# Retiming of the per-group side work (V transposes and copies, short convolution, log stage of the scores, squares and norm) among the matmul pieces, plus a zero-delay step in the task runner

A Trainium2 kernel in Tile, reviewed for correctness before it was run.

## The reference

~~~python
import math
import jax, jax.numpy as jnp
from jax import lax
import numpy as np
D_MODEL = 4096
BATCH = 1
SEQ = 256
DEPTH = 1
N_META = 16
ATTN_HEADS = 16
HEAD_DIM = 128
D_ATTN = ATTN_HEADS * HEAD_DIM
D_CONV = D_MODEL - D_ATTN
CONV_GROUPS = 16
CONV_WIDTH = 3
D_MIX = D_ATTN + D_CONV
D_IN = 4 * D_ATTN + 4 * D_CONV
Q_BLOCK = 128
EPS = 1e-6
kernel_name = "hymba_stickbreak_shortconv_hybrid"
def rmsnorm(x, g):
    xf = x.astype(jnp.float32)
    y = xf * lax.rsqrt(jnp.mean(xf * xf, axis=-1, keepdims=True) + EPS)
    return (y * g.astype(jnp.float32)).astype(x.dtype)
def group_rmsnorm(x, g, groups):
    shp = x.shape
    xf = x.astype(jnp.float32).reshape(shp[:-1] + (groups, shp[-1] // groups))
    y = xf * lax.rsqrt(jnp.mean(xf * xf, axis=-1, keepdims=True) + EPS)
    return (y.reshape(shp) * g.astype(jnp.float32)).astype(x.dtype)
def stick_breaking_attention(q, k, v):
    L = q.shape[2]
    scale = 1.0 / math.sqrt(HEAD_DIM)
    bounds = [(0, min(N_META, L))] + [(s, min(s + Q_BLOCK, L)) for s in range(N_META, L, Q_BLOCK)]
    outs = []
    for q0, q1 in bounds:
        qb = q[:, :, q0:q1].astype(jnp.float32)
        kb = k[:, :, :q1].astype(jnp.float32)
        vb = v[:, :, :q1].astype(jnp.float32)
        z = jnp.einsum('bhqd,bhkd->bhqk', qb, kb) * scale
        t_pos = jnp.arange(q0, q1)[:, None]
        s_pos = jnp.arange(q1)[None, :]
        mask = s_pos < t_pos
        log_beta = jax.nn.log_sigmoid(z)
        log_keep = jnp.where(mask, jax.nn.log_sigmoid(-z), 0.0)
        after = lax.cumsum(log_keep, axis=3, reverse=True) - log_keep
        a = jnp.where(mask, jnp.exp(log_beta + after), 0.0)
        outs.append(jnp.einsum('bhqk,bhkd->bhqd', a, vb))
    return jnp.concatenate(outs, axis=2).astype(v.dtype)
def short_conv(u, w):
    L = u.shape[1]
    up = jnp.pad(u, ((0, 0), (CONV_WIDTH - 1, 0), (0, 0)))
    y = up[:, 0:L] * w[0]
    for i in range(1, CONV_WIDTH):
        y = y + up[:, i:i + L] * w[i]
    return y
def hybrid_layer(x, norm_g, w_in, conv_w, attn_norm_g, conv_norm_g, w_out):
    B, L, _ = x.shape
    h = rmsnorm(x, norm_g)
    p = h @ w_in
    cuts = [D_ATTN, 2 * D_ATTN, 3 * D_ATTN, 4 * D_ATTN,
            4 * D_ATTN + D_CONV, 4 * D_ATTN + 2 * D_CONV, 4 * D_ATTN + 3 * D_CONV]
    q, k, v, g_attn, b_conv, c_conv, h_conv, z_conv = jnp.split(p, cuts, axis=-1)
    def heads(t):
        return t.reshape(B, L, ATTN_HEADS, HEAD_DIM).transpose(0, 2, 1, 3)
    o = stick_breaking_attention(heads(q), heads(k), heads(v))
    o = o.transpose(0, 2, 1, 3).reshape(B, L, D_ATTN)
    o = group_rmsnorm(o * jax.nn.silu(g_attn), attn_norm_g, ATTN_HEADS)
    y = b_conv * short_conv(c_conv * h_conv, conv_w)
    y = group_rmsnorm(y * jax.nn.silu(z_conv), conv_norm_g, CONV_GROUPS)
    return x + jnp.concatenate([o, y], axis=-1) @ w_out
def setup_inputs(seed: int = 0) -> dict:
    key = jax.random.key(seed)
    ks = jax.random.split(key, 10)
    f32 = jnp.float32
    x = jax.random.normal(ks[0], (BATCH, SEQ, D_MODEL), f32)
    meta_tokens = jax.random.normal(ks[1], (N_META, D_MODEL), f32)
    norm_g = 1.0 + 0.01 * jax.random.normal(ks[2], (DEPTH, D_MODEL), f32)
    w_in = jax.random.normal(ks[3], (DEPTH, D_MODEL, D_IN), f32) * (D_MODEL ** -0.5)
    conv_w = jax.random.normal(ks[4], (DEPTH, CONV_WIDTH, D_CONV), f32) * (CONV_WIDTH ** -0.5)
    attn_norm_g = 1.0 + 0.01 * jax.random.normal(ks[5], (DEPTH, D_ATTN), f32)
    conv_norm_g = 1.0 + 0.01 * jax.random.normal(ks[6], (DEPTH, D_CONV), f32)
    w_out = jax.random.normal(ks[7], (DEPTH, D_MIX, D_MODEL), f32) * (D_MIX ** -0.5)
    final_norm_g = 1.0 + 0.01 * jax.random.normal(ks[8], (D_MODEL,), f32)
    return {"x": x, "meta_tokens": meta_tokens, "norm_g": norm_g, "w_in": w_in,
            "conv_w": conv_w, "attn_norm_g": attn_norm_g, "conv_norm_g": conv_norm_g,
            "w_out": w_out, "final_norm_g": final_norm_g}
def reference(x, meta_tokens, norm_g, w_in, conv_w, attn_norm_g, conv_norm_g, w_out, final_norm_g):
    B = x.shape[0]
    meta = jnp.broadcast_to(meta_tokens.astype(x.dtype)[None], (B, N_META, D_MODEL))
    hs = jnp.concatenate([meta, x], axis=1)
    for l in range(DEPTH):
        hs = hybrid_layer(hs, norm_g[l], w_in[l], conv_w[l], attn_norm_g[l],
                          conv_norm_g[l], w_out[l])
    return rmsnorm(hs, final_norm_g)[:, N_META:]
_drawn_inputs = setup_inputs
def setup_inputs(seed=0):
    import zlib
    import numpy as np
    out = dict(_drawn_inputs(seed))
    spreads = {}
    factors = {'norm_g': 4.176, 'attn_norm_g': 8.0, 'conv_norm_g': 8.0, 'final_norm_g': 5.659}
    for name, (base, spread) in spreads.items():
        noise = np.random.default_rng([zlib.crc32(name.encode()), seed]).standard_normal(out[name].shape)
        drawn = base * np.exp(spread * noise) if base else spread * noise
        out[name] = __import__('jax').numpy.asarray(drawn.astype(out[name].dtype))
    for name, factor in factors.items():
        out[name] = (out[name] * factor).astype(out[name].dtype)
    return out
~~~

## The kernel before

This version passed the check below.

Parts that the change does not touch are left out, as marked.

~~~python
import math
from contextlib import ExitStack
import concourse.bass as bass
import concourse.tile as tile
from concourse import mybir
from concourse._compat import with_exitstack
F32 = mybir.dt.float32
F32R = mybir.dt.float32r
I32 = mybir.dt.int32
AF = mybir.ActivationFunctionType
ALU = mybir.AluOpType
AX = mybir.AxisListType
P = 128
D = 4096
KC = D // P
SEQ = 256
META = 16
L = SEQ + META
XROW = 320
HEADS = 16
UNITS = 32
UNITS_PER = 16
GROUPS = 8
EPS = 1e-6
ZW = 416
NEG = -1.0e30
SEED = float(0x5F1FFFF9)
NA = 2.38924456
NB = 0.703952253
RS = -0.375 * NB
WARM = 10
LOADS, SPLITS, RING = 7, 4, 6
HELD = (1, 4, 7, 10, 13)
LENT = (2, 0, 5, 3, 8, 6, 11, 9, 14, 12, 15)
SJ = (2, 0, 1, 5, 3, 4, 8, 6, 7, 11, 9, 10, 14, 12, 13, 15)
BARE = (10, 13)
OUT_ORDERS = (
# ... lines 38 to 42 left out
OUT_SJ = (8, 9, 10, 11, 12, 13)
MIXED = {(0, "A"): 1, (1, "B"): 2, (3, "A"): 3, (6, "B"): 4, (7, "B"): 6, (10, "A"): 5}
def hwid(g):
    return 384 if g == GROUPS + 3 else 512
def sevens(g):
    return OUT_SJ[1:3] if g == GROUPS else OUT_SJ if g > GROUPS else SJ if g else ()
def seven(g, j):
    return j in sevens(g)
def in_pieces():
    out, zone = [], []
    def pair(g, j):
        for q in "ABTU" if seven(g, j) else "AB":
            out.append((q, g, j))
    def block(u, b, kcs):
        for kc in kcs:
            out.append(("p", (u, b), kc))
    def blocks_of(g, pairs):
        return [(2 * g + u, b, kcs) for u, b in pairs for kcs in ((0, 1), (2, 3))]
    first = ((0, 0), (0, 1), (0, 2), (0, 3), (1, 0), (1, 1), (1, 2))
    last = ((1, 3),)
    for g in range(GROUPS):
        if g:
            for t in blocks_of(g - 1, last):
                block(*t)
        else:
            for j in range(KC // 2):
                pair(g, j)
                if 4 <= j < 13:
                    out.append(("x", j - 4))
        zone += [("R", g)] * (len(out) - len(zone))
        todo = blocks_of(g, first)
# ... lines 74 to 79 left out
        zone += [("S", g)] * (len(out) - len(zone))
    for i, t in enumerate(blocks_of(GROUPS - 1, last)):
        block(*t)
        if i:
            out.append(("m", 0))
    zone += [("Z", GROUPS - 1)] * (len(out) - len(zone))
    return out, zone
G0, CW0, AG0, CG0, NPAR = 0, 32, 80, 96, 112
@with_exitstack
def kernel_body(ctx, tc, xt, xin, xm, par, fg, w1, w2, out):
    nc = tc.nc
    const = ctx.enter_context(tc.tile_pool(name="const", bufs=1))
    wk = ctx.enter_context(tc.tile_pool(name="wk", bufs=1))
    wp = ctx.enter_context(tc.tile_pool(name="wp", bufs=4))
    wp.tile([P, 56], F32, name="pad_w", bufs=1)
    wk.tile([P, 46], F32, name="pad_wk")
    pp = ctx.enter_context(tc.tile_pool(name="pp", bufs=1, space=bass.MemoryType.PSUM))
    dp = ctx.enter_context(tc.tile_pool(name="dp", bufs=1, space=bass.MemoryType.DRAM))
# ... lines 98 to 100 left out
    def bank(nm, i=None):
        if i is None:
            i = free[0][turn[0] % len(free[0])]
            turn[0] += 1
        return pp.tile([P, 512], F32, tag=f"b{i}", name=nm)
    ones = wk.tile([P, P], F32, tag="zl0", name="ones")
# ... lines 107 to 110 left out
    pt = const.tile([P, NPAR], F32, name="pt")
# ... lines 112 to 114 left out
    for i, p in enumerate(pieces):
        if p[0] == "p":
            ends[p[1]] = i
        elif p[0] in "ABTU":
            top[p[1]] = i
        if p[0] == "p" and zone[i][0] == "S":
            fin[p[1][0] // 2] = i
    n1 = len(pieces)
    for g in range(GROUPS, GROUPS + 4):
        for at_, j in enumerate(OUT_ORDERS[g - GROUPS]):
            for q in "ABTU" if seven(g, j) else "AB":
                pieces.append((q, g, j))
                if g == GROUPS and (at_, q) in MIXED:
                    pieces.append(("m", MIXED[at_, q]))
                if g == GROUPS + 1 and (at_, q) == (4, "A"):
                    pieces.append(("k", 6))
        fin[g] = len(pieces) - 1
    for kc in range(8):
        pieces.append(("o", 8, kc))
    n = len(pieces)
    real = [i for i, p in enumerate(pieces) if p[0] in "ABTUpo"]
    nth = {i: sum(k < i for k in real) for i in range(n)}
    where, c1, c2 = {}, 0, 0
    for i, p in enumerate(pieces):
        if p[0] in "pAB" and i < n1:
            where[i] = w1[c1]
            c1 += 1
# ... lines 142 to 144 left out
    sumd = {j: dp.tile([P, 2, 4, P], F32, name=f"sumd{j}") for j in LENT}
    mixd = [dp.tile([P, 4, SEQ], F32, name=f"mixd{g}") for g in range(GROUPS - 1)]
    ident = const.tile([P, P], F32, name="ident")
# ... lines 148 to 150 left out
    eight = const.tile([P, META], F32, name="eight")
    nc.vector.memset(eight, 1.0)
    nc.gpsimd.affine_select(out=eight, in_=eight, pattern=[[-8, META]], compare_op=ALU.is_ge, fill=0.0,
                            base=0, channel_multiplier=1)
    nc.gpsimd.affine_select(out=eight, in_=eight, pattern=[[8, META]], compare_op=ALU.is_ge, fill=0.0,
                            base=7, channel_multiplier=-1)
    at = const.tile([P, 4 * P], F32, name="at")
    nc.vector.memset(at[:, :P], 0.0)
    a3 = const.tile([META, P], F32, name="a3")
    nc.vector.memset(a3, 0.0)
    zmask = const.tile([P, L], F32, name="zmask")
# ... lines 162 to 164 left out
    half = const.tile([P, 1], F32, name="half")
    nc.vector.memset(half, 0.5)
    rstd = const.tile([P, L], F32, name="rstd")
    rstd2 = const.tile([P, SEQ + 2], F32, name="rstd2")
    rt = const.tile([P, 2], F32, name="rt")
    rq = const.tile([P, 2], F32, name="rq")
    rt2 = const.tile([P, 2], F32, name="rt2")
    fac = const.tile([P, 8], F32, name="fac")
    sq9 = const.tile([P, 9], F32, name="sq9")
# ... lines 174 to 186 left out
    def small(nm):
        return [wk.tile([P, 8], F32, tag=f"sm{i}", name=f"{nm}{i}") for i in range(3)]
    xctx = ExitStack()
    xp = xctx.enter_context(tc.tile_pool(name="xp", bufs=1, side="right"))
    xs = [xp.tile([P, 4, 2, XROW], F32R, name=f"xs{j}") for j in range(8)]
    xp.tile([P, 40], F32, name="pad_x")
    sctx = ExitStack()
    sp = sctx.enter_context(tc.tile_pool(name="sp", bufs=1))
    S = {j: sp.tile([P, 2, 4, P], F32R, name=f"sum{j}") for j in HELD}
    xr = {}
    def load_x(j, parts=1):
        t = wk.tile([P, 2, L], F32, tag="cb0" if j % 2 else "cq", name=f"xr{j}")
# ... lines 199 to 202 left out
    def prep_x(j, parts=1):
        t = xr.pop(j)
        x = xs[j // 2][:, 2 * (j % 2):2 * (j % 2) + 2, :, :L]
        for i in range(2):
            g = pt[:, G0 + 2 * j + i:G0 + 2 * j + i + 1]
            if i or parts == 2:
                nc.vector.tensor_scalar(out=t[:, i, :], in0=t[:, i, :], scalar1=g, scalar2=None, op0=ALU.mult)
            else:
                nc.scalar.mul(out=t[:, i, :], in_=t[:, i, :], mul=g)
# ... lines 212 to 217 left out
        if j in HELD:
            token_sums(S[j], t[:, :, META:], j)
    def lent(j):
        return sp.tile([P, 2, 4, P], F32R, tag="lent", name=f"lent{j}", bufs=2)
    def late_sums(j):
        x = xs[j // 2][:, 2 * (j % 2):2 * (j % 2) + 2, :, META:L].bitcast(F32)
        t = wk.tile([P, 2, SEQ], F32, tag="cb1", name=f"xt{j}")
        nc.vector.tensor_tensor(out=t, in0=x[:, :, 0], in1=x[:, :, 1], op=ALU.add)
        d = lent(j)
        f = raw_sums(t, j)
        yield 3
        nc.scalar.copy(out=d[:, 0], in_=f)
        yield 1
        nc.vector.tensor_tensor(out=d[:, 1], in0=f, in1=d[:, 0].bitcast(F32), op=ALU.subtract)
        yield 1
        nc.sync.dma_start(out=sumd[j], in_=d.bitcast(F32))
    def kept_sums(d, t, j):
        f = raw_sums(t, f"o{j}", V)
        yield 1
        nc.scalar.copy(out=d[:, 0], in_=f)
        yield 1
        nc.vector.tensor_tensor(out=d[:, 1], in0=f, in1=d[:, 0].bitcast(F32), op=ALU.subtract)
    def raw_sums(t, j, v=nc.gpsimd):
        a11, a21 = t[:, 0, :P], t[:, 0, P:]
        a12, a22 = t[:, 1, :P], t[:, 1, P:]
        f = wk.tile([P, 4, P], F32, tag="u2", name=f"sf{j}", bufs=2)
# ... lines 244 to 253 left out
    def open_mix(g0):
        if g0 == 0:
            sctx.close()
        mixp = ctx.enter_context(tc.tile_pool(name=f"mixp{g0}", bufs=1))
        mixh.extend(mixp.tile([P, 4, SEQ], F32R, name=f"mixh{g}") for g in range(g0, g0 + 4))
        mixl.extend(mixp.tile([P, 4, SEQ], F32R, name=f"mixl{g}") for g in range(g0, g0 + 4))
    raws, splits, S2 = {}, {}, {}
    def load(i):
        p = pieces[i]
        if p[0] in "TU":
            return
        if p[:2] == ("A", 0) and p[2] > 0:
            load_x(p[2])
        if p[0] == "A" and 0 < p[1] < GROUPS and p[2] in LENT and seven(*p[1:]):
            S[p[2]] = lent(p[2])
            nc.sync.dma_start(out=S[p[2]].bitcast(F32), in_=sumd[p[2]])
        t = wp.tile([P, 1024], F32, tag="raw", name=f"raw{i}", bufs=5)
# ... lines 271 to 279 left out
        elif i < 2:
            for h in range(2):
                nc.sync.dma_start(out=t[:, 512 * h:512 * h + 512], in_=where[i][:, 512 * h:512 * h + 512])
                if i == 0 and h == 0:
                    nc.sync.dma_start(out=xr[0][:, 1:, :], in_=xt[:, 1:2, :])
        else:
# ... lines 286 to 288 left out
    def split(i):
# ... lines 290 to 298 left out
        if p[0] in "mk":
            t = raws.pop(i).rearrange("p (a b) -> p a b", a=4)
            if p[0] == "k":
                for q in range(2):
                    S2[12 + q] = wk.tile([P, 2, 4, P], F32R, tag="cb0" if q else "cq", name=f"osum{12 + q}")
# ... lines 304 to 307 left out
            for q in range(2):
                j = 2 * p[1] + q
                if j in OUT_SJ and j < 12:
                    S2[j] = fgs["pool"].tile([P, 2, 4, P], F32R, tag=f"keep{j - 8}", name=f"osum{j}")
                    later(now[0], kept_sums, S2[j], t[:, 2 * q:2 * q + 2], j)
            return lambda: nc.vector.tensor_tensor(out=lo, in0=t, in1=h.bitcast(F32), op=ALU.subtract)
        t = sums.pop(p) if p[0] in "TU" else raws.pop(i)
        two = p[0] in "AB" and seven(p[1], p[2])
        hw = hwid(p[1]) if p[0] in "ABTU" else 512
        w = hw if two and p[0] == "B" else 2 * hw
        if n - 8 <= i < n - RING:
            h, lo = (fgs["pool"].tile([P, 1024], F32R, tag=f"keep{2 * (i - n + 8) + q}", name=f"keep{i}_{q}")
                     for q in range(2))
        else:
            h = wp.tile([P, 1024], F32R, tag="wh", name=f"wh{i}", bufs=RING)
            lo = wp.tile([P, 1024], F32R, tag="wl", name=f"wl{i}", bufs=RING)
# ... lines 324 to 331 left out
        if parts == 2:
            return
        if two and p[0] == "A":
            sums[p] = t
        elif two:
            s = wp.tile([P, 1024], F32, tag="tt", name=f"t{i}", bufs=1)
# ... lines 338 to 351 left out
    psum = {}
    def mm_k(ps, b, k, h, lo):
        x = xs[k // 4][:, k % 4, :, :L]
        s = 0 if b < 2 else META - 2
        o = ps[:, s:L]
        nc.tensor.matmul(out=o, lhsT=h, rhs=x[:, 0, s:], start=k == 0, stop=False)
        nc.tensor.matmul(out=o, lhsT=h, rhs=x[:, 1, s:], start=False, stop=False)
# ... lines 359 to 369 left out
    USES = {"A": (P1, D12), "B": (D11,), "T": (P5, P7), "U": (D21, P6)}
    def works(i):
        _, g, j = pieces[i]
        lo_, hi_ = slice(0, hwid(g)), slice(hwid(g), 2 * hwid(g))
        def a(t, kk):
            k = 2 * j + kk
            if g >= GROUPS:
                return [m[k // 4][:, k % 4, t * P:(t + 1) * P] for m in (mixh, mixl)]
            return [xs[k // 4][:, k % 4, q, META + t * P:META + (t + 1) * P] for q in range(2)]
        if not seven(g, j):
            return {"A": ((D11, a(0, 0), lo_), (D21, a(1, 0), lo_), (D12, a(0, 1), hi_), (D22, a(1, 1), hi_)),
                    "B": ((D11, a(0, 1), lo_), (D21, a(1, 1), lo_), (D12, a(0, 0), hi_), (D22, a(1, 0), hi_))}
        def s(q):
            t = (S2 if g >= GROUPS else S)[j]
            return [t[:, 0, q - 1], t[:, 1, q - 1]]
        return {"A": ((D12, s(4), hi_), (P1, a(0, 0), lo_)), "B": ((D11, a(0, 1), lo_),),
# ... lines 386 to 406 left out
            mm_p(key, p[2], st, wh[:, c], wl[:, c])
    def block_bank(i):
        kind, g = zone[i]
        (u, b), d = pieces[i][1], 4 * (g % 2)
        if kind == "R":
            return d + 2
        if kind == "Z":
            return d
        return d + D22 if g else (4, 5, 6, 0, 1, 2, 4)[4 * u + b]
    def spare(i):
        kind, g = zone[i] if i < n1 else ("Z", GROUPS - 1)
        d = 4 * (g % 2)
        if kind == "R":
            return [d + 3, 7 - d] if g else [7]
        if kind == "Z":
            return [d + 3, d + 1, d + 2]
        return [d + D22] if g else [7]
    tasks, now = [], [0]
    def later(at, fn, *args):
        tasks.append((at, fn, args))
    def run_tasks(i):
        while True:
            ready = [t for t in tasks if t[0] <= i]
            if not ready:
                return
            t = min(ready, key=lambda t: t[0])
            tasks.remove(t)
            g = t[2] if t[1] is None else t[1](*t[2])
            if g is not None:
                k = next(g, None)
                if k is not None:
                    tasks.append((after(i, k), None, g))
    V, A, G, T = nc.vector, nc.scalar, nc.gpsimd, nc.tensor
    def finish_stats():
        sst = wk.tile([P, 8], F32, tag="sm3", name="sst")
        V.tensor_reduce(out=sst[:, 0:1], in_=sq9[:, 0:4], axis=AX.X, op=ALU.add)
        V.tensor_reduce(out=sst[:, 1:2], in_=sq9[:, 4:8], axis=AX.X, op=ALU.add)
        V.tensor_copy(out=sst[:, 2:3], in_=sq9[:, 8:9])
        rep = wk.tile([P, 3, P], F32, tag="u2", name="rep", bufs=2)
        for i in range(3):
            V.tensor_scalar(out=rep[:, i, :], in0=ones, scalar1=sst[:, i:i + 1], scalar2=None, op0=ALU.mult)
        ss = bank("ss_x")
        T.matmul(out=ss[:, :META], lhsT=rep[:, 2, :], rhs=eight, start=True, stop=True)
        T.matmul(out=ss[:, META:META + P], lhsT=rep[:, 0, :], rhs=ident, start=True, stop=True)
        T.matmul(out=ss[:, META + P:L], lhsT=rep[:, 1, :], rhs=ident, start=True, stop=True)
        x, y, t = (wk.tile([P, L], F32, tag=q, name=f"st{q}", bufs=2 if q == "u2" else 1) for q in ("u2", "zl0", "kT1"))
        u = rsqrt_raw(ss[:, :L], 32, EPS, x, y, t)
        V.tensor_scalar(out=rstd, in0=u, scalar1=RS, scalar2=None, op0=ALU.mult)
        V.tensor_tensor(out=rstd2, in0=rstd[:, META - 2:], in1=rstd[:, META - 2:], op=ALU.mult)
        u = rsqrt_raw(sst[:, :2], D, EPS, *(q[:, :2] for q in small("rt")))
        V.tensor_scalar(out=rt, in0=u, scalar1=RS, scalar2=None, op0=ALU.mult)
        V.tensor_scalar(out=rq, in0=rt, scalar1=1.0 / math.sqrt(P), scalar2=None, op0=ALU.mult)
        V.tensor_tensor(out=rt2, in0=rt, in1=rt, op=ALU.mult)
        for q in range(4):
            V.tensor_scalar(out=fac[:, 2 * q:2 * q + 2], in0=rt if q < 2 else rt2, scalar1=RS, scalar2=None,
                            op0=ALU.mult)
    def blocks(dst, src, n, i, engines):
        d = dst.rearrange("p (c x) -> p c x", c=n)
        s = src.rearrange("p (c x) -> p c x", c=n)
        for j in range(4):
            e = engines[(i + j) % len(engines)]
            e(out=d[32 * j:32 * j + 32, :, 32 * i:32 * i + 32], in_=s[32 * i:32 * i + 32, :, 32 * j:32 * j + 32])
    cy = {}
    def k_block(u, src):
        kt = wk.tile([P, L], F32, tag=f"kT{u % 2}", name=f"kT{u}")
        V.tensor_tensor(out=kt, in0=src, in1=rstd, op=ALU.mult)
        hd[u, "k"] = kt
    def v_block(u, src, at_, at2):
        vt = wk.tile([P, 448], F32, tag="zm", name=f"vt{u}")
        G.memset(vt[:, L:L + META], 0.0)
        V.tensor_tensor(out=vt[:, :L], in0=src, in1=rstd, op=ALU.mult)
        def vtrans():
            y = wk.tile([P, 416], F32, tag="zs", name=f"yv{u}")
            V.transpose(out=y[:, :L + META], in_=vt[:, :L + META])
            later(at2, vcopies, y)
        def vcopies(y):
            vv = wk.tile([P, 2 * P], F32, tag=f"vv{u % 2}", name=f"vv{u}")
            for i, k in enumerate((0, 1, 1, 1) if u < 2 else (0, 0, "p", "U") if u % 2 else (0, 0, "p", "p")):
                if k:
                    yield k
                blocks(vv, y[:, :2 * P], 2, i, (A.copy,))
            yield 1 if u < 2 else "p" if u % 2 else "U"
            v3 = wk.tile([META, P], F32, tag=f"v3{u % 2}", name=f"v3{u}")
            for i in range(4):
                A.copy(out=v3[:, 32 * i:32 * i + 32], in_=y[32 * i:32 * i + META, 2 * P:2 * P + 32])
            hd[u, "v"] = (vv, v3)
        later(at_, vtrans)
    def c_block(u, src):
        c = wk.tile([P, SEQ + 2], F32, tag="cc", name=f"cc{u}")
        V.tensor_tensor(out=c, in0=src, in1=rstd2, op=ALU.mult)
        hd[u, "c"] = c
    def h_block(u, src, at_):
        c = hd.pop((u, "c"))
        V.tensor_tensor(out=c, in0=src, in1=c, op=ALU.mult)
        def conv():
            y = wk.tile([P, SEQ], F32, tag=f"cy{u % 2}", name=f"cy{u}")
            w = [pt[:, CW0 + 3 * u + i:CW0 + 3 * u + i + 1] for i in range(3)]
            A.mul(out=y, in_=c[:, 0:SEQ], mul=w[0])
            yield "p"
            V.scalar_tensor_tensor(out=y, in0=c[:, 1:SEQ + 1], scalar=w[1], in1=y, op0=ALU.mult, op1=ALU.add)
            V.scalar_tensor_tensor(out=y, in0=c[:, 2:SEQ + 2], scalar=w[2], in1=y, op0=ALU.mult, op1=ALU.add)
            cy[u] = y
        later(at_, conv)
    def plain_block(u, b, e):
        ps = psum.pop((u, b, "p"))
        if b == 0:
            k_block(u, ps[:, :L])
        elif b == 1:
            g = u // 2
            v_block(u, ps[:, :L], *((after(e, 1), after(e, 2)) if not g else
                                    (slot(g, 13, "U"), slot(g + 1, 0, "U") if u < 15 else slot(g, 14, "U")) if u % 2 else
                                    (slot(g, 8, "p"), slot(g, 10, "U"))))
        elif b == 2:
            c_block(u, ps[:, META - 2:L])
        else:
            h_block(u, ps[:, META - 2:L], slot(u // 2 + 1, 1, "U") if u % 2 and u < 15 else
                    slot(u // 2, 8, "U") if u % 2 == 0 and u else after(e, 1 if u else 8))
    gr = {}
    def evict(g):
        s = gr[g] = {}
        cq = s["cq"] = wk.tile([P, 2, 512], F32, tag="cq", name=f"cq{g}")
        cb = s["cb"] = wk.tile([P, 2, 512], F32, tag=f"cb{g % 2}", name=f"cb{g}")
        d11, d21, d12 = (psum.pop((g, q)) for q in (D11, D21, D12))
        if g:
            p1, p5, p7, p6 = (psum.pop((g, q)) for q in (P1, P5, P7, P6))
            A.copy(out=cq[:, 0], in_=p1)
            for o, x, y, op in ((cb[:, 0], p6, cq[:, 0], ALU.add), (cq[:, 1], p7, cb[:, 0], ALU.add),
                                (cq[:, 0], d11, cq[:, 0], ALU.add), (cb[:, 1], p5, cq[:, 1], ALU.subtract),
                                (cq[:, 1], d21, cq[:, 1], ALU.add), (cb[:, 0], p5, cb[:, 0], ALU.subtract),
                                (cb[:, 0], d12, cb[:, 0], ALU.add)):
                V.tensor_tensor(out=o, in0=x, in1=y, op=op)
        else:
            for x, o in ((d11, cq[:, 0]), (d21, cq[:, 1]), (d12, cb[:, 0]), (psum.pop((g, D22)), cb[:, 1])):
                A.copy(out=o, in_=x)
        for c, q in (("cq", "h"), ("cb", "c")):
            v = s[c].rearrange("p t (u w x) -> p t u w x", u=2, w=2)
            s[q] = v[:, :, :, 0, :], v[:, :, :, 1, :]
    def silu(g, q):
        z = gr[g][q][1]
        s = wk.tile([P, 2, 2, P], F32, tag="u2", name=f"sg{q}{g}", bufs=2)
        for t in range(2):
            A.activation(out=s[:, t], in_=z[:, t], func=AF.Sigmoid, scale=rt[:, t:t + 1])
            G.tensor_tensor(out=z[:, t], in0=z[:, t], in1=s[:, t], op=ALU.mult)
    def conv_out(g):
        bb, z = gr[g]["c"]
        for t in range(2):
            G.tensor_tensor(out=z[:, t], in0=z[:, t], in1=bb[:, t], op=ALU.mult)
            for u in range(2):
                y = cy[2 * g + u].rearrange("p (t x) -> p t x", t=2)
                G.tensor_tensor(out=z[:, t, u], in0=z[:, t, u], in1=y[:, t], op=ALU.mult)
    def squares(g, q):
        y = gr[g][q][1]
        if "ss" not in gr[g]:
            gr[g]["ss"] = wk.tile([P, 8], F32, tag="sm3", name=f"ss{g}")
        ss = gr[g]["ss"]
        j = wk.tile([P, P], F32, tag="junk", name=f"j{q}{g}")
        f = 0 if q == "h" else 4
        for t in range(2):
            if t and q == "c":
                yield "U"
            for u in range(2):
                c = f + 2 * u + t
                A.activation(out=j, in_=y[:, t, u], func=AF.Square, scale=(rt if q == "h" else rt2)[:, t:t + 1],
                             accum_out=ss[:, c:c + 1])
    def norm(g):
        ss = gr[g]["ss"]
        r = rsqrt_raw(ss, P, EPS, *small(f"n{g}_"))
        V.tensor_tensor(out=ss, in0=r, in1=fac, op=ALU.mult)
        for f, q in ((0, "h"), (4, "c")):
            if q == "h":
                yield "U"
            y = gr[g][q][1]
            for t in range(2):
# ... lines 580 to 586 left out
    def mix_out(g, q, us, o):
        m0 = 0 if q == "h" else 2
        gc = AG0 if q == "h" else CG0
        for i, u in enumerate(us):
            p = o[:, i * SEQ:(i + 1) * SEQ]
            gn = pt[:, gc + 2 * g + u:gc + 2 * g + u + 1]
            if g < GROUPS - 1:
                m = wk.tile([P, SEQ], F32, tag="u2", name=f"mf{q}{g}_{u}", bufs=2)
# ... lines 595 to 598 left out
                A.mul(out=h, in_=p, mul=gn)
                V.scalar_tensor_tensor(out=lo, in0=p, scalar=gn, in1=h.bitcast(F32), op0=ALU.mult, op1=ALU.subtract)
    def q_t(g):
        q = gr[g]["h"][0]
        o = bank(f"qT{g}", free[0][0] if g < GROUPS - 1 else free[0][2])
        for u in range(2):
            for t in range(2):
                c = (2 * u + t) * P
                T.transpose(out=o[:, c:c + P], in_=q[:, t, u], identity=ident)
        yield 1
        A.copy(out=q, in_=o.rearrange("p (u t x) -> p t u x", u=2, t=2))
    def scores(g):
        q = gr[g]["h"][0]
        z, zm, l = {}, {}, {}
        for u in range(2):
            kt = hd[2 * g + u, "k"]
            z[u] = bank(f"z{g}_{u}", free[0][u])
            T.matmul(out=z[u][:, :144], lhsT=q[:, 0, u], rhs=kt[:, :144], start=True, stop=True)
            T.matmul(out=z[u][:, 144:ZW], lhsT=q[:, 1, u], rhs=kt, start=True, stop=True)
        yield 1
        for u in range(2):
            zm[u] = (wk.tile([P, 512], F32, tag="u2", name=f"zm{g}_{u}", bufs=2) if u else
                     wk.tile([P, 448], F32, tag="zm", name=f"zm{g}_{u}"))[:, :ZW]
            l[u] = wk.tile([P, 448], F32, tag=f"zl{u}", name=f"zl{g}_{u}")[:, :ZW]
            V.scalar_tensor_tensor(out=zm[u][:, :144], in0=z[u][:, :144], scalar=rq[:, 0:1], in1=zmask[:, P:],
                                   op0=ALU.mult, op1=ALU.add)
            V.scalar_tensor_tensor(out=zm[u][:, 144:], in0=z[u][:, 144:ZW], scalar=rq[:, 1:2], in1=zmask,
                                   op0=ALU.mult, op1=ALU.add)
            A.activation(out=l[u], in_=zm[u], func=AF.Abs)
        for u in range(2):
            A.activation(out=l[u], in_=l[u], func=AF.Tanh, scale=0.5)
        yield 1
        for u in range(2):
            A.activation(out=l[u], in_=l[u], func=AF.Ln, scale=0.5, bias=half)
            gr[g]["z", u] = zm[u], l[u]
    def weights(g, u):
        zm, l = gr[g].pop(("z", u))
        s = wk.tile([P, 416], F32, tag="zs", name=f"zs{g}_{u}")
        A.activation(out=s, in_=zm, func=AF.Relu)
        yield "p"
        for c, n in ((0, 144), (144, L)):
            V.tensor_tensor_scan(out=l[:, c:c + n][:, ::-1], data0=s[:, c:c + n][:, ::-1],
                                 data1=l[:, c:c + n][:, ::-1], initial=0.0, op0=ALU.add, op1=ALU.subtract)
        V.tensor_tensor(out=s, in0=zm, in1=l, op=ALU.subtract)
        yield "p" if u else "U"
        za = wk.tile([P, 512], F32, tag="u2", name=f"za{g}_{u}", bufs=2) if u else wk.tile([P, 448], F32, tag="zm", name=f"za{g}_{u}")
        za = za[:, :448]
        G.memset(za[:, 3 * P:], 0.0)
        a = za[:, P:3 * P].rearrange("p (a b) -> p a b", a=2)
        A.activation(out=a, in_=s[:, :288].rearrange("p (a b) -> p a b", a=2)[:, :, :P], func=AF.Exp)
        A.activation(out=za[:, :P], in_=s[:, 272:400], func=AF.Exp)
        A.activation(out=za[:, 3 * P:3 * P + META], in_=s[:, P:P + META], func=AF.Exp)
        A.activation(out=za[:, 3 * P + 32:3 * P + 32 + META], in_=s[:, 400:], func=AF.Exp)
        gr[g]["za", u] = za
    def trans(g, u):
        za = gr[g].pop(("za", u))
        y = wk.tile([P, 448], F32, tag=f"zl{u}", name=f"ya{g}_{u}")
        V.transpose(out=y, in_=za)
        last = g == GROUPS - 1
        for i in range(4):
            if i != 1 and not (last and i == 3):
                yield 1 if last else "UUpU"[i]
            blocks(at[:, P:], y[:, :3 * P], 3, i, (A.copy, V.tensor_copy) if last else (A.copy,))
        A.copy(out=at[:META, P - META:P], in_=y[96:96 + META, 400:416])
        A.copy(out=a3[:, P - META:], in_=y[96:96 + META, 432:448])
    def po_mm(g, u, o):
        vv, v3 = hd[2 * g + u, "v"]
# ... lines 666 to 673 left out
    def conv_t(us):
        o = bank(f"ct{us[0]}")
        for n, u in enumerate(us):
            for t in range(2):
                T.transpose(out=o[:, n * SEQ + t * P:n * SEQ + (t + 1) * P], in_=cy[u][:, t * P:(t + 1) * P], identity=ident)
        yield 1
        for n, u in enumerate(us):
            A.copy(out=cy[u], in_=o[:, n * SEQ:(n + 1) * SEQ])
    def po(g, u):
        o = bank(f"po{g}_{u}")
        po_mm(g, u, o)
        yield 1
        po_out(g, u, o)
    def mix(g, q):
        o = bank(f"mx{q}{g}")
        for u in range(2):
            mix_t(g, q, u, o[:, u * SEQ:(u + 1) * SEQ])
        yield 1
        mix_out(g, q, (0, 1), o)
    def after(i, k):
        if k in ("U", "p"):
            return next((j for j in range(i + 1, min(i + 12, n1)) if pieces[j][0] == k and (k == "U" or pieces[j][2] % 2 == 0)),
                        after(i, 1))
        return real[min(nth[i] + k, len(real) - 1)]
    def slot(g, c, q="B"):
        i = pieces.index(("A", g, sevens(g)[c]))
        return i + "ABTUpq".index(q)
    def plan_group(g):
        f = fin[g]
        e = ends[2 * g + 1, 3]
        end = g == GROUPS - 1
        later(after(f, 1), silu, g, "h")
        later(after(f, 2), q_t, g)
        later(after(f, 2), silu, g, "c")
        later(after(f, 4), scores, g)
        if not end:
            at_ = lambda c, q: slot(g + 1, c, q)
            later(at_(2, "U"), weights, g, 0)
            later(at_(3, "p"), weights, g, 1)
            later(at_(3, "p"), trans, g, 0)
            later(at_(4, "B"), conv_t, (2 * g, 2 * g + 1))
            later(at_(4, "U"), conv_out, g)
            later(at_(6, "B"), po, g, 0)
            later(at_(6, "T"), trans, g, 1)
            later(at_(7, "p"), squares, g, "c")
            later(at_(8, "B"), po, g, 1)
            later(at_(9, "U"), squares, g, "h")
            later(at_(11, "p"), norm, g)
            later(at_(13, "B"), mix, g, "h")
            later(at_(13, "U"), mix, g, "c")
            return
        later(after(f, 7), weights, g, 0)
        later(after(f, 10), weights, g, 1)
        later(after(f, 10), trans, g, 0)
        later(after(e, 5), conv_t, (2 * g, 2 * g + 1))
        later(after(e, 7), conv_out, g)
        later(after(f, 13), po, g, 0)
        later(after(f, 13), trans, g, 1)
        later(after(f, 17), po, g, 1)
        later(after(f, 17), squares, g, "c")
        later(after(f, 19), squares, g, "h")
        later(after(f, 20), norm, g)
        later(after(f, 22), mix, g, "h")
        later(after(f, 23), mix, g, "c")
    res, fgs, acc, sqs = [], {}, [], []
    def open_tail():
        hd["w_out"] = True
        xctx.close()
        open_mix(4)
        tp = ctx.enter_context(tc.tile_pool(name="tp", bufs=1, side="right"))
        res.extend(tp.tile([P, D], F32, name=f"res{t}") for t in range(2))
        acc.extend(tp.tile([P, 1], F32, name=f"acc{t}") for t in range(2))
        sqs.extend(tp.tile([P, 1], F32, name=f"sq{t}") for t in range(4))
        fgs["pool"] = tp
        for q in range(4):
            tp.tile([P, 1024], F32R, tag=f"keep{q}", name=f"none{q}")
        tp.tile([P, 22], F32, name="pad_k")
    def cols(nb):
        return (nb * 512, 512) if nb < 6 else (3072 + (nb - 6) * 384, 384 if nb < 8 else 256)
    def load_res(nb):
# ... lines 754 to 756 left out
        if nb % 2 == 0:
            fgs["tile"] = wk.tile([P, 1024], F32, tag="cb1", name=f"fg{nb}")
# ... lines 759 to 762 left out
    def out_sums(g):
        c, hw = 1024 * (g - GROUPS), hwid(g)
        p1, p5, p7, p6 = (psum.pop((g, q))[:, :hw] for q in (P1, P5, P7, P6))
        (r11, r12), (r21, r22) = ([res[t][:, c + hw * q:c + hw * q + hw] for q in range(2)] for t in range(2))
        s = wk.tile([P, 512], F32, tag="u2", name=f"os{g}", bufs=2)[:, :hw]
# ... lines 768 to 795 left out
    def out_block(nb, t):
        c, w = cols(nb)
        r = res[t][:, c:c + w]
        y = wk.tile([P, 512], F32, tag="u2", name=f"y{nb}_{t}", bufs=2)[:, :w]
# ... lines 800 to 807 left out
        if 0 < nb < 8:
            later(after(now[0], 2 * (nb % 2) + t + 1), add_up, nb, t, q)
    def out_blocks(g):
        nb = 2 * (g - GROUPS)
        for q, b, t in ((D11, 0, 0), (D12, 1, 0), (D21, 0, 1), (D22, 1, 1)):
            psum["o", nb + b, t] = psum.pop((g, q))
# ... lines 814 to 820 left out
    def finish(t):
        x, xb, y, ys, u = (const.tile([P, 1], F32, name=f"fin{t}_{i}") for i in range(5))
        v = nc.vector
        v.scalar_tensor_tensor(out=x, in0=sqs[t], scalar=1.0 / D, in1=acc[t], op0=ALU.mult, op1=ALU.add)
        v.tensor_scalar(out=y.bitcast(I32), in0=x.bitcast(I32), scalar1=-0.5, scalar2=SEED,
                        op0=ALU.mult, op1=ALU.add)
        v.tensor_scalar(out=xb, in0=x, scalar1=NB * NB, scalar2=None, op0=ALU.mult)
        v.tensor_scalar(out=u, in0=y, scalar1=y, scalar2=x, op0=ALU.mult, op1=ALU.mult)
        v.tensor_scalar(out=y, in0=u, scalar1=-NA, scalar2=y, op0=ALU.add, op1=ALU.mult)
        v.tensor_scalar(out=u, in0=y, scalar1=y, scalar2=xb, op0=ALU.mult, op1=ALU.mult)
        v.tensor_scalar(out=ys, in0=y, scalar1=RS, scalar2=None, op0=ALU.mult)
        v.tensor_scalar(out=u, in0=u, scalar1=-10.0 / 3.0, scalar2=u, op0=ALU.add, op1=ALU.mult)
        v.tensor_scalar(out=u, in0=u, scalar1=5.0, scalar2=ys, op0=ALU.add, op1=ALU.mult)
        c = 0
        for w, eng in ((256, v), (512, nc.scalar), (1024, v), (1024, nc.scalar), (1280, v)):
            r = res[t][:, c:c + w]
            if eng is v:
                v.tensor_scalar(out=r, in0=r, scalar1=u, scalar2=None, op0=ALU.mult)
            else:
                nc.scalar.mul(out=r, in_=r, mul=u)
            nc.sync.dma_start(out=out[t * P:(t + 1) * P, c:c + w], in_=r)
            c += w
    load_x0 = wk.tile([P, 2, L], F32, tag="cq", name="xr0")
    nc.sync.dma_start(out=load_x0[:, :1, :], in_=xt[:, :1, :])
    xr[0] = load_x0
    loaded, halved = 0, 0
    for g in range(GROUPS):
        plan_group(g)
    for q, j in enumerate(LENT):
        later(after(top[0], 12 * q // 5 + 1), late_sums, j)
    tasks.sort(key=lambda t: t[0])
    later(top[0], finish_stats)
    rest = []
# ... lines 854 to 856 left out
    for i in range(1 - SPLITS, n):
# ... lines 858 to 874 left out
        while halved < until:
# ... lines 876 to 878 left out
            if r:
                rest.append(r)
        if i <= top[0]:
            lows()
        if i < 0:
            continue
        if i < n1:
            if p[0] == "p" and p[2] == 3:
                later(i + 1, plain_block, *p[1], i)
            if i in top.values():
                later(i + 1, evict, p[1])
                if p[1] == GROUPS - 1:
                    open_mix(0)
            if i == n1 - 1:
                open_tail()
        elif p[0] in "ABTUmk":
            g = p[1]
            if p[0] == "U" and p[2] == sevens(g)[-1]:
                later(i + 1, out_sums, g)
            for q, j in enumerate((9, 14) if g == GROUPS else (10, 6)):
                if p[0] == "B" and p[2] == j:
                    load_res(2 * (g - GROUPS) + q)
            if i == fin[g]:
                later(i + 1, out_blocks, g)
# ... lines 903 to 914 left out
        lows()
    assert not tasks
    finish(0)
    for i in range(n - 8, n):
# ... lines 919 to 921 left out
def _w1(w_in, np):
# ... lines 923 to 926 left out
    for p in in_pieces()[0]:
        if p[0] in "AB":
# ... lines 929 to 931 left out
            k1, k2 = (2 * p[2], 2 * p[2] + 1)[::1 if p[0] == "A" else -1]
            out.append(np.concatenate([t[:, k1] for t in n1] + [t[:, k2] for t in n2], axis=1))
        elif p[0] == "p":
            (u, kind), kc = p[1:]
            out.append(kinds[kind][u][:, 8 * kc:8 * kc + 8].reshape(P, 1024))
    return np.ascontiguousarray(np.stack(out))
def kernel(**inputs):
# ... lines 939 to 946 left out
    w1 = _w1(w_in, np)
    w = w_out.reshape(2, GROUPS, 2, P, D).transpose(1, 0, 2, 3, 4).reshape(UNITS, P, D)
    out = []
    for c in range(0, 4096, 1024):
        hw = hwid(GROUPS + c // 1024)
        for j in OUT_ORDERS[c // 1024]:
            m1, m2 = w[2 * j], w[2 * j + 1]
            for a, b in ((m1, m2), (m2, m1)):
                t = np.zeros((P, 1024), w.dtype)
                t[:, :2 * hw] = np.concatenate([a[:, c:c + hw], b[:, c + hw:c + 2 * hw]], axis=1)
                out.append(t)
    thin = w[:, :, 3840:].reshape(8, 4, P, 256).transpose(0, 2, 1, 3).reshape(8, P, 1024)
    w2 = np.concatenate([np.stack(out), thin], axis=0)
# ... lines 960 to 975 left out
    args = [nc.dram_tensor(n, a.shape, mybir.dt.from_np(a.dtype), kind="ExternalInput").ap()
            for n, a in arrays.items()]
    o = nc.dram_tensor("out", (SEQ, D), F32, kind="ExternalOutput").ap()
# ... lines 979 to 983 left out
~~~

## The change

The kernel streams weight pieces through TensorE and hangs the attention, convolution and normalisation work of each group on chosen pieces through `later` and generator yields. This change moves several of those steps to other pieces, so that the ScalarE and VectorE work is spread more evenly and TensorE waits less. The last V copies of odd units now follow in the same step as the fourth block, for which `run_tasks` learns that a yielded 0 means "this piece". The arithmetic is meant to be the same as before.

~~~diff
--- before.py
+++ after.py
@@ -434,9 +434,9 @@
             g = t[2] if t[1] is None else t[1](*t[2])
             if g is not None:
                 k = next(g, None)
                 if k is not None:
-                    tasks.append((after(i, k), None, g))
+                    tasks.append((after(i, k) if k else i, None, g))
     V, A, G, T = nc.vector, nc.scalar, nc.gpsimd, nc.tensor
     def finish_stats():
         sst = wk.tile([P, 8], F32, tag="sm3", name="sst")
         V.tensor_reduce(out=sst[:, 0:1], in_=sq9[:, 0:4], axis=AX.X, op=ALU.add)
@@ -484,9 +484,9 @@
             for i, k in enumerate((0, 1, 1, 1) if u < 2 else (0, 0, "p", "U") if u % 2 else (0, 0, "p", "p")):
                 if k:
                     yield k
                 blocks(vv, y[:, :2 * P], 2, i, (A.copy,))
-            yield 1 if u < 2 else "p" if u % 2 else "U"
+            yield 1 if u < 2 else 0 if u % 2 else "p"
             v3 = wk.tile([META, P], F32, tag=f"v3{u % 2}", name=f"v3{u}")
             for i in range(4):
                 A.copy(out=v3[:, 32 * i:32 * i + 32], in_=y[32 * i:32 * i + META, 2 * P:2 * P + 32])
             hd[u, "v"] = (vv, v3)
@@ -513,15 +513,15 @@
             k_block(u, ps[:, :L])
         elif b == 1:
             g = u // 2
             v_block(u, ps[:, :L], *((after(e, 1), after(e, 2)) if not g else
-                                    (slot(g, 13, "U"), slot(g + 1, 0, "U") if u < 15 else slot(g, 14, "U")) if u % 2 else
-                                    (slot(g, 8, "p"), slot(g, 10, "U"))))
+                                    (slot(g, 14, "p"), slot(g + 1, 1, "U") if u < 15 else slot(g, 14, "U")) if u % 2 else
+                                    (slot(g, 8, "p"), slot(g, 9, "U"))))
         elif b == 2:
             c_block(u, ps[:, META - 2:L])
         else:
-            h_block(u, ps[:, META - 2:L], slot(u // 2 + 1, 1, "U") if u % 2 and u < 15 else
-                    slot(u // 2, 8, "U") if u % 2 == 0 and u else after(e, 1 if u else 8))
+            h_block(u, ps[:, META - 2:L], slot(u // 2 + 1, 0, "p") if u % 2 and u < 15 else
+                    slot(u // 2, 11, "U") if u % 2 == 0 and u else after(e, 1 if u else 8))
     gr = {}
     def evict(g):
         s = gr[g] = {}
         cq = s["cq"] = wk.tile([P, 2, 512], F32, tag="cq", name=f"cq{g}")
@@ -626,9 +626,9 @@
                                    op0=ALU.mult, op1=ALU.add)
             A.activation(out=l[u], in_=zm[u], func=AF.Abs)
         for u in range(2):
             A.activation(out=l[u], in_=l[u], func=AF.Tanh, scale=0.5)
-        yield 1
+        yield 1 if g == GROUPS - 1 else "U"
         for u in range(2):
             A.activation(out=l[u], in_=l[u], func=AF.Ln, scale=0.5, bias=half)
             gr[g]["z", u] = zm[u], l[u]
     def weights(g, u):
@@ -716,10 +716,10 @@
             later(at_(6, "B"), po, g, 0)
             later(at_(6, "T"), trans, g, 1)
             later(at_(7, "p"), squares, g, "c")
             later(at_(8, "B"), po, g, 1)
-            later(at_(9, "U"), squares, g, "h")
-            later(at_(11, "p"), norm, g)
+            later(at_(8, "U"), squares, g, "h")
+            later(at_(9, "p"), norm, g)
             later(at_(13, "B"), mix, g, "h")
             later(at_(13, "U"), mix, g, "c")
             return
         later(after(f, 7), weights, g, 0)
~~~

## The check

The check is the build for the chip, then a run in the instruction-level simulator with its race detector on. The run must end, and the outputs must be finite and agree with the reference within bounds. The ways it can end:

A. it passes
B. a data race: two accesses to the same memory (SBUF, PSUM or DRAM) that nothing orders, a PSUM bank conflict among them
C. a semaphore race: a wait that different increments can meet, or an increment or clear that is not ordered with a wait and can change what the wait sees
D. deadlock or hang: instructions wait on each other for ever, whether the build finds the cycle, the simulator stops, or the run times out
E. NaN or inf turns up in an output or on the way
F. wrong values: finite, but they differ from the reference by more than the check allows
G. a read of memory that was never written or still holds another tile's data, or an access out of bounds
H. the build refuses the kernel: no space, an operand or instruction that the hardware rules do not allow, or a check of the builder such as low-precision accumulation
I. the chip stops the program with an error

## The review, before the run

Only trace positions change. No tile, shape, PSUM bank call, DMA or formula is new. The risks are a consumer traced before its producer, a missing dictionary key, or a cycle over a one-slot tag.

**Layout.** `in_pieces` is partly hidden. Sixteen SJ pairs, fourteen half blocks and `BARE = (10, 13)` (SJ places 10 and 13) fit six pieces per slot, four in the bare slots. Slot c then starts at 6c up to 10; slots 11 to 15 start at 64, 70, 76, 80 and 86. S ends at 91, R takes 92 to 95, and the period is 96. The offsets below rest on this.

**V, even units.**
- `vt` (tag `zm`) is written at 24 and transposed at 52.
- The copies run at 57, 58 and 68, and `v3` at 74. `yv` (tag `zs`) is free before the odd transpose at 84.
- `vv0` is first written at 57, after the previous group's `po` at 37.

**V, odd units.**
- `vt` is written at 76 and transposed at 84, before `scores` takes `zm` at 96.
- The copies run at 9, 10 and 15 of the next frame. The yielded 0 puts `v3` at 15 too.
- `hd[u, "v"]` is needed by `po` at 49.
- For u = 15, `at2` (83) lies before `at_` (84). `later` then makes `vcopies` ready at once, and it ends at 91, long before `after(f, 17)`.

**First doubtful place: tag `zs` at piece 15.** `weights(g, 0)` is also due at 15. It stands earlier in the sorted list than the appended continuation, and `min` takes the first minimum. So the Relu that first writes `zs{g}_0` is traced before the last reads of `yv`. The Relu must wait for the release of `yv`. Those reads need only `y`, an already placed `vv1`, and a `v31` slot whose last reader was a frame earlier. None depends on the Relu, so they can be scheduled ahead and there is no cycle.

**Second doubtful place: tag `junk` at piece 51.** `squares(g, "c")` starts at 46 and continues at 51, where `squares(g, "h")` now starts and is traced first. `jh` waits for `jc`, whose last two writers come later in the trace. Both tasks write `ss`, but in different columns: 0 to 3 for h, 5 and 7 for the rest of c. With overlap judged by region there is no edge back. Only whole-tile tracking would close a cycle. This place deserves the least trust.

**Precedent.** The earlier version already had this pattern. `late_sums` for q = 2 starts at `top[0]+5`, where q = 0 still owes its subtract from `f`. That puts three `u2` tiles on two slots, with the new one traced first, and it passed.

**Convolution.**
- Even units: `cc` is written at 36 and updated at 48. `conv` runs at 67 and 68, before the odd `cc` at 92.
- Odd units: the update is at 0, `conv` at 4 and 10.
- `conv_t` reads `cy` at 25 and `conv_out` at 27. The old `cy` tiles are finished by then.

**Scores.** Ln moves from 1 to 3, and `weights` first uses `gr[g]["z", u]` at 15. `zl0` and `zl1` are not reused before 22 and 38. The last group keeps its yield of 1.

**Squares and norm.** `po_out` for u = 1 runs at 50, so squares h at 51 reads finished data. `norm` at 58 has all eight columns. Its scaling is at 63 and `mix` at 77.

**Task runner.** A yielded 0 re-enters at the same `i` and is picked up by the `while` loop. The leading zeros in `vcopies` are never yielded. The moved `after(…, "p")` steps find a piece inside their window: 68 to 74, 67 to 68, 84 to 90.

**PSUM and numerics.** No moved step calls `bank`, so the rotation is unchanged. The values computed are the same. Tile derives the semaphores from the new trace.

Chances: A 86%, B 2%, C 1%, D 6%, E 1%, F 1%, G 1%, H 2%, I 0%.
Forecast: A.

## The result

The version deadlocked.

~~~text
DeadlockException: Deadlock detected!
Tile jh0_3185 (needed by I-3186, InstActivation from kernel.py::569) is waiting for a slot of tag 'junk' of pool 'wk' (bufs=1); all of that tag's slots are held by jc0_3100.
Tile raw137_3290 (needed by I-3291, InstDMACopy from kernel.py::287) is waiting for a slot of tag 'raw' of pool 'wp' (bufs=5); all of that tag's slots are held by raw128_3136, raw131_3173, raw132_3196, raw133_3231, raw134_3261.
If the tiles on a line above must be live at the same time, raise bufs= for their tag or give some of them another tag.
  line 979, in kernel: with tile.TileContext(nc) as tc:
~~~

## The repair

A later version passed the same check. Against the failing version:

~~~diff
--- before.py
+++ after.py
@@ -475,19 +475,19 @@
         vt = wk.tile([P, 448], F32, tag="zm", name=f"vt{u}")
         G.memset(vt[:, L:L + META], 0.0)
         V.tensor_tensor(out=vt[:, :L], in0=src, in1=rstd, op=ALU.mult)
         def vtrans():
             y = wk.tile([P, 416], F32, tag="zs", name=f"yv{u}")
             V.transpose(out=y[:, :L + META], in_=vt[:, :L + META])
             later(at2, vcopies, y)
         def vcopies(y):
             vv = wk.tile([P, 2 * P], F32, tag=f"vv{u % 2}", name=f"vv{u}")
-            for i, k in enumerate((0, 1, 1, 1) if u < 2 else (0, 0, "p", "U") if u % 2 else (0, 0, "p", "p")):
+            for i, k in enumerate((0, 1, 1, 1) if u < 2 else (0, 0, "p", 1) if u % 2 else (0, 0, "p", "p")):
                 if k:
                     yield k
                 blocks(vv, y[:, :2 * P], 2, i, (A.copy,))
             yield 1 if u < 2 else 0 if u % 2 else "p"
             v3 = wk.tile([META, P], F32, tag=f"v3{u % 2}", name=f"v3{u}")
             for i in range(4):
                 A.copy(out=v3[:, 32 * i:32 * i + 32], in_=y[32 * i:32 * i + META, 2 * P:2 * P + 32])
             hd[u, "v"] = (vv, v3)
         later(at_, vtrans)
@@ -508,19 +508,19 @@
             cy[u] = y
         later(at_, conv)
     def plain_block(u, b, e):
         ps = psum.pop((u, b, "p"))
         if b == 0:
             k_block(u, ps[:, :L])
         elif b == 1:
             g = u // 2
             v_block(u, ps[:, :L], *((after(e, 1), after(e, 2)) if not g else
-                                    (slot(g, 14, "p"), slot(g + 1, 1, "U") if u < 15 else slot(g, 14, "U")) if u % 2 else
+                                    ((slot(g, 14, "p"), slot(g + 1, 1, "U")) if u < 15 else (slot(g, 13, "U"), slot(g, 14, "U"))) if u % 2 else
                                     (slot(g, 8, "p"), slot(g, 9, "U"))))
         elif b == 2:
             c_block(u, ps[:, META - 2:L])
         else:
             h_block(u, ps[:, META - 2:L], slot(u // 2 + 1, 0, "p") if u % 2 and u < 15 else
                     slot(u // 2, 11, "U") if u % 2 == 0 and u else after(e, 1 if u else 8))
     gr = {}
     def evict(g):
         s = gr[g] = {}
@@ -556,20 +556,18 @@
                 G.tensor_tensor(out=z[:, t, u], in0=z[:, t, u], in1=y[:, t], op=ALU.mult)
     def squares(g, q):
         y = gr[g][q][1]
         if "ss" not in gr[g]:
             gr[g]["ss"] = wk.tile([P, 8], F32, tag="sm3", name=f"ss{g}")
         ss = gr[g]["ss"]
         j = wk.tile([P, P], F32, tag="junk", name=f"j{q}{g}")
         f = 0 if q == "h" else 4
         for t in range(2):
-            if t and q == "c":
-                yield "U"
             for u in range(2):
                 c = f + 2 * u + t
                 A.activation(out=j, in_=y[:, t, u], func=AF.Square, scale=(rt if q == "h" else rt2)[:, t:t + 1],
                              accum_out=ss[:, c:c + 1])
     def norm(g):
         ss = gr[g]["ss"]
         r = rsqrt_raw(ss, P, EPS, *small(f"n{g}_"))
         V.tensor_tensor(out=ss, in0=r, in1=fac, op=ALU.mult)
         for f, q in ((0, "h"), (4, "c")):
@@ -709,19 +707,19 @@
         if not end:
             at_ = lambda c, q: slot(g + 1, c, q)
             later(at_(2, "U"), weights, g, 0)
             later(at_(3, "p"), weights, g, 1)
             later(at_(3, "p"), trans, g, 0)
             later(at_(4, "B"), conv_t, (2 * g, 2 * g + 1))
             later(at_(4, "U"), conv_out, g)
             later(at_(6, "B"), po, g, 0)
             later(at_(6, "T"), trans, g, 1)
-            later(at_(7, "p"), squares, g, "c")
+            later(at_(7, "U"), squares, g, "c")
             later(at_(8, "B"), po, g, 1)
             later(at_(8, "U"), squares, g, "h")
             later(at_(9, "p"), norm, g)
             later(at_(13, "B"), mix, g, "h")
             later(at_(13, "U"), mix, g, "c")
             return
         later(after(f, 7), weights, g, 0)
         later(after(f, 10), weights, g, 1)
         later(after(f, 10), trans, g, 0)
~~~

## Which parts matter

Each of these was run through the same check:

- the repair without its part at lines 517 to 517 (from `(slot(g, 14, "p"), slot(g + 1, 1, "U") if u < 15 else slot(g, 14, "U")`) of the failing version: passed the check
- the repair without its part at lines 718 to 718 (from `later(at_(7, "p"), squares, g, "c")`) of the failing version: passed the check
- only the part of the repair at lines 565 to 566 (from `if t and q == "c":`) of the failing version: deadlocked ("DeadlockException: Deadlock detected! / Tile za1_0_4536 (needed by I-4537, InstMemset from kernel.py::644) is waiting for a slot of tag 'zm' of pool 'wk' (bufs=1); all of that tag's slots are held by zm1_0_4133. / Tile zs1_0_4414 (needed by I-4415, InstActivation from kernel.py::635) is waiting for a slot of tag 'zs' of pool 'wk' (bufs=1); all of that tag's slots are held by yv3_3822.")
- the repair without its part at lines 484 to 484 (from `for i, k in enumerate((0, 1, 1, 1) if u < 2 else (0, 0, "p", "U") if u`) of the failing version: deadlocked ("DeadlockException: Deadlock detected! / Tile za1_0_4536 (needed by I-4537, InstMemset from kernel.py::644) is waiting for a slot of tag 'zm' of pool 'wk' (bufs=1); all of that tag's slots are held by zm1_0_4133. / Tile zs1_0_4414 (needed by I-4415, InstActivation from kernel.py::635) is waiting for a slot of tag 'zs' of pool 'wk' (bufs=1); all of that tag's slots are held by yv3_3822.")
- only the part of the repair at lines 484 to 484 (from `for i, k in enumerate((0, 1, 1, 1) if u < 2 else (0, 0, "p", "U") if u`) of the failing version: deadlocked, as before
- only the part of the repair at lines 517 to 517 (from `(slot(g, 14, "p"), slot(g + 1, 1, "U") if u < 15 else slot(g, 14, "U")`) of the failing version: deadlocked, as before

## Why

Two one-slot tags of pool `wk` are each wanted by a new tile before the code has finished with the old one. In both places the waiting instruction and the instructions that would free the slot are on ScalarE.

**Tag `junk`, the one reported.** `squares(g, "c")` starts at `at_(7, "p")`, writes its t = 0 half, and reaches `if t and q == "c":` / `yield "U"`. The next "U" piece is that of place 8. The change moved `squares(g, "h")` from `at_(9, "U")` to `at_(8, "U")`, which is the same piece. In `run_tasks`, `min` takes the first of equal keys, and the h task stands in the list ahead of the appended continuation.

The code order for group 0, which the tile names give, is therefore:

1. `jc0` is first written.
2. All four Squares of `jh0` are traced.
3. The last two Squares into `jc0` are traced.

`jh0` waits for the slot of `jc0`. That slot is released only after all accessors of `jc0`, two of which stand behind `jh0` on the same engine. Nothing reads `j`; it only takes the discarded output, but it still occupies the slot.

The `raw137` line looks like a consequence. The repair leaves that tag alone, and the repaired version passes. The code that frees `raw` tiles is left out, so the link cannot be traced.

**Tag `zs`, hidden behind the first.** The change starts `vcopies` of the odd units 3 to 13 at `slot(g + 1, 1, "U")` instead of place 0. Its steps "p", "U" and then 0 put the fourth `blocks` call and the `v3` copies on the "U" piece of place 2. `weights(g, 0)` is due there too and is traced first.

So `yv3` is written, then the Relu into `zs1_0`, then the last reads of `yv3` by `A.copy`. The Relu waits for `yv3`, whose release needs copies behind it on ScalarE. The `za1_0` line follows from this: `zm1_0` is still to be read by the Relu and by the subtract that follows it.

**What repairs it.**
- Deleting the `yield "U"` in `squares` puts all writes of `jc` before `jh`. Alone it clears the `junk` line, and the build then stops on `zs`.
- Changing the fourth step of `vcopies` from `"U"` to `1` brings the last reads of `yv` ahead of place 2's "U". Leaving it out of the repair deadlocks on `zs`. Alone it leaves the kernel deadlocked "as before".
- The u = 15 times at line 517 and the move to `at_(7, "U")` at line 718 are not needed. The repair without either one passed. Leaving out both at once was not run.
- The repair without only the `squares` part was not run. With `at_(7, "U")` the yield would still lead to place 8's "U", so it should still deadlock (not run).

These two edits are a cure. The lives of the two tiles on each tag no longer interleave, and no check is bypassed.

**Not settled.** The messages name holders and waiters, not the scheduler's rule. The freeing copies of `yv3` take no data from the Relu, and each message shows at most one waiter per engine or queue. That fits an engine's instructions not being taken past a blocked one ahead of them. For `junk`, a dependency through the shared tile `ss` is not excluded.

## On a chip

The build ends with the exception, so this version yields no program to run. If the same code order were emitted with matching waits, ScalarE would hang at the Square or the Relu, because the Trainium skill's page "PSUM — Partial Sum Buffer" says that the ScalarE queue is strict FIFO. Nothing was run on a chip.

## The review in hindsight

The review found both places, including the trace order, and then cleared them, `junk` with the remark that it "deserves the least trust". For `zs` it wrote: "None depends on the Relu, so they can be scheduled ahead and there is no cycle." For `junk` it wrote: "Only whole-tile tracking would close a cycle." Both steps checked data dependencies only. It never asked which engine held the waiter and which held the releaser. `A.activation(out=j, …)` frees `junk` behind another `A.activation`, and the `A.copy` calls on `y` stand behind `A.activation(out=s, in_=zm, func=AF.Relu)`: ScalarE in both cases.

The precedent did not match. In `late_sums` the new `u2` tile comes from `raw_sums(t, j, v=nc.gpsimd)`, while the old one is freed by `nc.vector.tensor_tensor`. Waiter and releaser are apparently on different engines there, so its passing said nothing about a one-engine inversion.

The piece counts of 15 and 51 were good: the tiles that collide there are those that the messages name. The u = 15 ordering was rightly judged harmless, since the repair without line 517 passed. D received 6%, although two inversions on one-slot tags had been found.

## What to carry to other kernels

When generator steps are moved, list for every bufs=1 tag the first write of the new tile and the last access of the old one in trace order, ties at one step included. Where an engine has to issue its instructions in the order written, treat a new tile traced before the old tile's last access as a deadlock when the waiting instruction and the releasing one are both on that engine; the absence of a data dependency on the waiting instruction did not save `zs` here. A tile that only takes discarded output counts as well. After one inversion is cured, look for the next, since the message named only the first.
